# A change to a kernel

A Trainium2 kernel in raw Bass. Each change is traced through the code before it is run; then its result is given, and at the end why.

## The inputs

From the reference program:

~~~python
D_MODEL = 1024
BATCH = 1
SEQ = 256
DEPTH = 2
HEAD_DIM = 64
N_HEADS_A = D_MODEL // (2 * HEAD_DIM)
N_HEADS_B = D_MODEL // (2 * HEAD_DIM)
N_HEADS_C = D_MODEL // (2 * HEAD_DIM)
A_WIDTH = N_HEADS_A * HEAD_DIM
B_WIDTH = N_HEADS_B * HEAD_DIM
HYB_IN = 3 * A_WIDTH + 3 * B_WIDTH + N_HEADS_B
DIFF_QK = 2 * N_HEADS_C * HEAD_DIM
DIFF_V = N_HEADS_C * 2 * HEAD_DIM
D_FF = 2816
CONV_WIDTH = 3
ROPE_THETA = 10000.0
DILATED_PATTERNS = ((128, 1), (512, 4), (2048, 16))
BLOCK_Q = 128
NORM_EPS = 1e-6
SUBLN_EPS = 1e-5
N_EVEN = (DEPTH + 1) // 2
N_ODD = DEPTH // 2
CHUNK = 64
Q_BLOCK = 128
EPS = 1e-6
A_HEADS = 8
A_NOPE = 64
A_ROPE = 32
A_VDIM = 64
A_QLORA = 256
A_KVLORA = 128
B_HEADS = 4
B_DIM = 64
POOL_WINDOWS = (2, 4, 8, 16)
POOL_CH = 64
A_WIDTH_2 = A_HEADS * A_VDIM
B_WIDTH_2 = B_HEADS * B_DIM
C_WIDTH = len(POOL_WINDOWS) * POOL_CH
D_MIX = A_WIDTH_2 + B_WIDTH_2 + C_WIDTH
A_IN = A_QLORA + A_KVLORA + A_ROPE
B_IN = 3 * B_WIDTH_2
D_IN = A_IN + B_IN + C_WIDTH
def setup_inputs(seed=0):
    out = dict(first_inputs(seed))
    for name, value in second_inputs(seed + 1).items():
        if name != "x":
            out[name + "_2"] = value
    return out
def setup_inputs(seed=0):
    import zlib
    import numpy as np
    out = dict(_drawn_inputs(seed))
    spreads = {}
    factors = {'q_norm_g_2': 5.3,
     'kv_norm_g_2': 3.049,
     'final_g_2': 21.821,
     'pool_scale_2': 2.824,
     'b_group_2': 15.222}
    for name, (base, spread) in spreads.items():
        noise = np.random.default_rng([zlib.crc32(name.encode()), seed]).standard_normal(out[name].shape)
        drawn = base * np.exp(spread * noise) if base else spread * noise
        out[name] = __import__('jax').numpy.asarray(drawn.astype(out[name].dtype))
    for name, factor in factors.items():
        out[name] = (out[name] * factor).astype(out[name].dtype)
    return out
~~~

## The kernel

This version passes the check below. Parts that the changes do not touch are left out, as marked.

~~~python
import math
import numpy as np
import concourse.bass as bass
from concourse import mybir
from contextlib import ExitStack
F32 = mybir.dt.float32
F32R = mybir.dt.float32r
ALU = mybir.AluOpType
ACT = mybir.ActivationFunctionType
AX = mybir.AxisListType
P = 128
S = 256
NT = S // P
D = 1024
KT = D // P
HD = 64
# ... lines 17 to 26 left out
AHEAD = 2
NEG = -1e30
EPS = 1e-6
# ... lines 30 to 32 left out
MLA_SCALE = float(MLA_QK) ** -0.5
# ... lines 34 to 87 left out
SMALL, SMALL_N = _columns([
# ... lines 89 to 103 left out
HALVES = {False: [(0, 0), (0, 1), (1, 0), (1, 1)], True: [(0, 0), (1, 0), (0, 1), (1, 1)]}
# ... lines 105 to 109 left out
def build(nc, x, stream, router, small, const, fgain, out):
    es = ExitStack()
    with es:
        def sb(name, shape, dt=F32):
            return es.enter_context(nc.sbuf_tensor(name, shape, dt))
        def sem(name):
            return es.enter_context(nc.semaphore(name))
# ... lines 117 to 159 left out
        dT = rope_b[0:HD, :, :].rearrange("p t d -> p (t d)").rearrange("p (g s) -> p g s", g=4)
# ... lines 161 to 163 left out
        sml = sb("small_sb", [P, SMALL_N])
# ... lines 165 to 169 left out
        msq = sb("msq", [P, 16])
        cssq = sb("c_ssq", [P, 4])
        crs = sb("c_rstd", [P, 4])
        hss = sb("head_ssq", [P, 16])
        hrs = sb("head_rstd", [P, 16])
        gain_sub = sb("gain_sub", [P, 1])
        gained_ssq = sb("gained_ssq", [P, NT, 2])
        both_rstd = sb("both_rstd", [P, NT])
# ... lines 178 to 183 stand in the diff
        f_w = [s[:, i * S:(i + 1) * S] for s, i in ((spare_c, 1), (spare_c, 2), (spare_s, 0), (spare_s, 1),
                                                    (spare_c, 0), (spare_s, 2))]
        rope_flat, stick_flat = (a[:, :, :].rearrange("p t d -> p (t d)") for a in (rope_a, sT))
# ... lines 187 to 224 left out
        zero = sb("zero", [P, P], F32R)
        B = [es.enter_context(nc.psum_tensor(f"bank{i}", [P, 512], F32)) for i in range(8)]
# ... lines 227 to 233 stand in the diff
        pool_step = sem("pool_step")
        t_done, t_high, t_low = map(sem, ("t_done", "t_high_ready", "t_low_ready"))
        h_ready, bank_done = sem("h_ready"), sem("bank_done")
        dve_step, act_step = sem("dve_step"), sem("act_step")
        qk_tok_ready, qk_tr, qkT_ready, v_ready = map(sem, ("qk_tok_ready", "qk_transposed", "qkT_ready", "v_ready"))
        rows_done, fmask_ready = sem("forget_rows_done"), sem("forget_mask_ready")
        f_z, f_neg, f_ln, negc_ready = map(sem, ("forget_z_ready", "forget_neg_ready", "forget_ln_ready", "neg_c_ready"))
        s_done, nm_ready, p_ready, p_tr, pT_ready, pv_done, o_done = map(sem, (
            "scores_done", "neg_max_ready", "probs_ready", "probs_transposed", "probsT_ready", "pv_done", "o_done"))
        hss_ready, hrs_ready, lam_sum, lam_exp = map(sem, ("head_ssq_ready", "head_rstd_ready", "lam_sum", "lam_exp"))
        row_done, row_ready, gate_ready = map(sem, ("rstd_row_done", "rstd_row_ready", "gate_ready"))
        conv_init, conv_ready, silu_ready, hid_ready, g_high, g_low = map(sem, (
            "conv_init", "conv_ready", "silu_ready", "hid_ready", "hid_high_ready", "hid_low_ready"))
        m_silu, m_hid, m_tr, m_turned = map(sem, (
            "expert_silu_ready", "expert_hid_ready", "expert_hid_transposed", "expert_hid_turned"))
        zero_ready = sem("zero_ready")
        slot_in = [[sem(f"expert_part_in{i}_{half}") for half in range(2)] for i in range(SLOTS)]
        part_used = sem("expert_part_used")
        lanes_ready, place_done, pick_ready, turner_ready, spread_done, spread_ready, comb_ready, route_ready = map(sem, (
            "lanes_ready", "places_done", "pick_ready", "turner_ready", "spread_done", "spread_ready", "combine_ready",
            "route_ready"))
        tok_high_ready, tok_low_ready, gx_done, x_even, x_odd = map(sem, (
            "tok_high_ready", "tok_low_ready", "slots_gathered", "slots_even_ready", "slots_odd_ready"))
        ys_half_done, ys_high_ready, ys_ready, sc_done = map(sem, (
            "result_half_done", "result_high_ready", "result_ready", "scatter_done"))
        over_turn = [sem(f"overflow_turn{l}") for l in range(LAYERS)]
        over_in = [sem(f"overflow_chunk_in{l}") for l in range(LAYERS)]
        c_ssq_ready, c_rstd_ready, c_tok_ready, mla_group, mla_q_copied = map(sem, (
            "c_ssq_ready", "c_rstd_ready", "c_tok_ready", "mla_group_done", "mla_q_copied"))
        z_done, na_ready, nexp_ready, ln_ready, sp_ready, cum_done, d_ready, a_ready, spv_done = map(sem, (
            "stick_z_done", "stick_na_ready", "stick_exp_ready", "stick_ln_ready", "stick_sp_ready", "stick_cum_done",
            "stick_d_ready", "stick_a_ready", "stick_pv_done"))
        pool_d, pool_dT, pool_y = map(sem, ("pool_d_done", "pool_dT_ready", "pool_y_done"))
        router_in, router_high, router_low = map(sem, ("router_in", "router_high_ready", "router_low_ready"))
        r_products, r_bias = sem("router_products_done"), sem("router_bias_done")
        r_sub, r_exp, r_dif, r_exp2 = map(sem, (
            "router_sub_ready", "router_exp_ready", "router_dif_ready", "router_exp2_ready"))
        block = es.enter_context(nc.Block())
        def cs(name, a=0, b=None):
            lo, hi = CONST[name]
            return con[:, lo + a:hi if b is None else lo + b]
        def ps(name, a=0, b=None):
            lo, hi = SMALL[name]
            return sml[:, lo + a:hi if b is None else lo + b]
        ident = cs("ident")
        @block.sync
        def _(sync):
# ... lines 281 to 291 stand in the diff
            sync.dma_start(con[:, CONST_HEAD:], const[:, CONST_HEAD:]).then_inc(const_in, 16)
            sync.dma_start(fg[:, :], fgain[0]).then_inc(fg_in, 16)
            sync.dma_start(both_gain[:, :], fgain[0][0:1, :].rearrange("a (k p) -> p (a k)", p=P),
                           allow_slow_non_contiguous=True).then_inc(gain_in, 16)
# ... lines 296 to 304 left out
            def load_part(l, i):
# ... lines 306 to 316 left out
                elif at == 12:
                    sync.wait_ge(ssq_ready, 4 * (7 + 2 * l))
# ... lines 319 to 343 left out
        def _(pool):
            step = [0]
            def link(ins):
                step[0] += 1
                ins.then_inc(pool_step, 1)
                pool.wait_ge(pool_step, step[0])
            pool.wait_ge(head_in, 16)
            norm = [0]
            def rms(by_half=False, final=False, latent=False):
                order = HALVES[by_half]
                norm[0] += 1
                for t in range(NT):
                    pool.wait_ge(ssq_ready, 4 * norm[0] - 3 + order.index((t, 1)))
                    link(nc.gpsimd.tensor_scalar(msq[:, t:t + 1], ssq[:, t, 0:1], ssq[:, t, 1:2], EPS, ALU.add, ALU.add))
                    nc.gpsimd.tensor_tensor(rstd[:, t:t + 1], msq[:, t:t + 1], cs("minus_half", 0, 1), ALU.pow)\
                        .then_inc(rstd_ready, 1)
                    if final:
                        link(nc.gpsimd.tensor_scalar(eps_msq[:, t:t + 1], msq[:, t:t + 1], EPS, 0.0, ALU.mult, ALU.add))
                    if latent:
                        latent_eps(t, msq[:, t:t + 1])
# ... lines 364 to 378 stand in the diff
            pool.wait_ge(const_in, 16)
            for j in range(8):
                pool.wait_ge(hss_ready, j + 1)
                cols = slice(2 * j, 2 * j + 2)
                link(nc.gpsimd.tensor_scalar(msq[:, cols], hss[:, cols], 1.0 / P, SUB_EPS, ALU.mult, ALU.add))
                nc.gpsimd.tensor_tensor(hrs[:, cols], msq[:, cols], cs("minus_half", 0, 2), ALU.pow).then_inc(hrs_ready, 1)
            rms(True)
            rms(False, True)
            for l in range(LAYERS):
                if l:
                    pool.wait_ge(part_used, last_part(14) + 1)
                pool.dma_start(router_raw, router[l]).then_inc(router_in, 16)
                if l:
# ... lines 392 to 401 stand in the diff
                    for e in range(NE):
                        pool.wait_ge(over_turn[l], 3 + 12 * e if e else 1)
# ... lines 404 to 407 left out
        def _(act):
            step = [0]
            norm = [0]
            def link(ins):
                step[0] += 1
                ins.then_inc(act_step, 1)
                act.wait_ge(act_step, step[0])
            def split(c, off=0):
                u = c % RING
                if S_LAYER[1] <= c < S_LAYER[1] + RING:
                    act.wait_ge(part_used, last_part(RING + u) + 1)
                if c >= RING or not isinstance(off, int):
                    act.wait_ge(chunk_used, off * RING + (c - RING + 1))
                n = WIDTH.get(c, CH) // 2
                for half in range(2):
                    cols = slice(half * n, half * n + n)
                    act.wait_ge(half_in[u][half], (off + c // RING) * 16 + 16)
                    nc.scalar.activation(wh[:, u, cols], raw[:, u, cols], ACT.Copy).then_inc(w_high, 1)
            def rms(additions, by_half=False, pieces=range(4)):
                for i, (t, half) in enumerate(HALVES[by_half]):
# ... lines 428 to 434 left out
                    nc.scalar.activation(tok[:, t, cols], h[:, t, cols], ACT.Square, scale=float(D) ** -0.5,
                                         accum_out=ssq[:, t, half:half + 1]).then_inc(ssq_ready, 1)
            def squares_of_gained():
                for i, (t, half) in enumerate(HALVES[False]):
                    act.wait_ge(gained_ready, i + 1)
                    cols = slice(half * 512, half * 512 + 512)
                    nc.scalar.activation(tok[:, t, cols], v[:, t, cols], ACT.Square, scale=float(D) ** -0.5,
                                         accum_out=gained_ssq[:, t, half:half + 1]).then_inc(ssq_ready, 1)
# ... lines 443 to 458 left out
            def copy_v(c, banks, at, factor=None, norm=None):
                act.wait_ge(chunk_used, c + 1)
                if factor is not None:
                    act.wait_ge(rstd_ready, 2 * norm + 2)
                for t in range(NT):
                    scale = 1.0 if factor is None else factor[:, t:t + 1]
                    nc.scalar.activation(v[:, t, at:at + 512], B[banks + t][:, :], ACT.Copy, scale=scale).then_inc(v_ready, 1)
# ... lines 466 to 498 left out
            def plain(c0, n):
                for c in range(c0, c0 + n):
                    split(c + AHEAD)
# ... lines 502 to 539 left out
            def moe(l):
# ... lines 541 to 593 left out
                    act.wait_ge(turn_is, 3 + 12 * NE)
                if l + 1 < LAYERS:
                    split(S_LAYER[l + 1])
# ... lines 597 to 606 stand in the diff
            act.wait_ge(f_neg, 1)
            link(nc.scalar.activation(f_w[2], f_w[1], ACT.Exp))
            nc.scalar.activation(f_w[3], f_w[2], ACT.Ln, bias=1.0).then_inc(f_ln, 1)
# ... lines 610 to 612 left out
            plain(C_HYB_OUT, 3)
# ... lines 614 to 621 left out
            split(C_FFN[0] - 1 + AHEAD)
# ... lines 623 to 635 left out
            plain(C_DIFF_OUT, 3)
            ffn_high(1)
            split(C_FFN[1] - 1 + AHEAD)
            glu(1)
            for l in range(LAYERS):
                c0 = S_LAYER[l]
                factor, norm = ((both_rstd, 5), (rstd, 7))[l]
                if l == 0:
                    raw_high(t_layer(0, 0), 4, lambda k: both_gain[:, k:k + 1], c0 - 1)
                    plain(c0, 1)
                    squares_of_gained()
                    plain(c0 + 1, 1)
                else:
                    high(t_layer(l, 0), xh, lambda k: ps("norm1_g", l * KT + k, l * KT + k + 1), c0)
                    rms(5 + 2 * l)
                    plain(c0, 2)
                act.wait_ge(chunk_used, c0 + 2)
                for t in range(NT):
                    for j, (a, b) in enumerate(((0, 256), (256, 384))):
                        ins = nc.scalar.activation(c_tok[:, t, a:b], B[t][:, a:b], ACT.Square,
                                                   accum_out=cssq[:, 2 * t + j:2 * t + j + 1])
                ins.then_inc(c_ssq_ready, 1)
# ... lines 658 to 667 left out
                def mla_plain(i, at, with_v):
# ... lines 669 to 671 left out
                    for t in range(NT):
                        src = B[first + t][:, 0:512 if with_v else 384].rearrange("p (a d) -> p a d", a=4)
                        if with_v:
                            nc.scalar.activation(v[:, t, 256 * (i % 2):256 * (i % 2) + 256].rearrange("p (a d) -> p a d", a=4),
                                                 src[:, :, HD:2 * HD], ACT.Copy).then_inc(v_ready, 1)
                        nc.scalar.activation(mla_tok[i % 2][:, t, :].rearrange("p (a d) -> p a d", a=4)[:, :, 0:HD],
                                             src[:, :, 0:HD], ACT.Copy).then_inc(mla_q_copied, 1)
# ... lines 679 to 713 left out
                act.wait_ge(rstd_ready, 2 * (6 + 2 * l) + 2)
# ... lines 715 to 721 left out
        def _(dve):
            step = [0]
            tt, ts, stt = nc.vector.tensor_tensor, nc.vector.tensor_scalar, nc.vector.scalar_tensor_tensor
            def link(ins):
                step[0] += 1
                ins.then_inc(dve_step, 1)
                dve.wait_ge(dve_step, step[0])
            def split(c, off=0, halves=range(2)):
                u = c % RING
                if S_LAYER[1] <= c < S_LAYER[1] + RING:
                    dve.wait_ge(part_used, last_part(2 * RING + u) + 1)
                n = WIDTH.get(c, CH) // 2
                for half in halves:
                    cols = slice(half * n, half * n + n)
                    dve.wait_ge(w_high, off * (2 * RING) + (2 * c + half + 1))
                    tt(wl[:, u, cols], raw[:, u, cols], wh[:, u, cols].bitcast(F32), ALU.subtract).then_inc(w_low, 1)
            def plain(c0, n):
                for c in range(c0, c0 + n):
                    split(c + AHEAD)
            def normed(n):
                dve.wait_ge(rstd_ready, 2 * n + 1)
                ts(tok[:, 0, :], h[:, 0, :], rstd[:, 0:1], None, ALU.mult).then_inc(tok_ready, 1)
                dve.wait_ge(rstd_ready, 2 * n + 2)
                for half in range(2):
                    cols = slice(half * 512, half * 512 + 512)
                    ts(tok[:, 1, cols], h[:, 1, cols], rstd[:, 1:2], None, ALU.mult).then_inc(tok_ready, 1)
# ... lines 748 to 755 left out
            def rope(n, c, banks, cos, sin, norm=None):
# ... lines 757 to 761 left out
                if norm is not None:
                    dve.wait_ge(rstd_ready, 2 * norm + 2)
                for t in range(NT):
# ... lines 765 to 774 left out
                    tt(qk_tok[:, t, :], rope_a[:, t, :], rope_b[:, t, :], ALU.add).then_inc(qk_tok_ready, 1)
# ... lines 776 to 785 left out
            def attention(first, n, masks, scale, dv, diff, between=None, score_bank=0, turned_bank=6):
# ... lines 787 to 795 left out
                def probs(a):
# ... lines 797 to 801 left out
                    nc.vector.tensor_copy(prT[:, a % 2, :], B[turned_bank + a % 2][:, 0:384]).then_inc(pT_ready, 1)
                    if diff and a % 2:
                        dve.wait_ge(dve_step, step[0])
                        step[0] += 1
                        ts(rden[:, a, :], rden[:, a, :], lamb[:, 6:7], None, ALU.mult).then_inc(dve_step, 1)
# ... lines 807 to 825 left out
                def rest():
                    probs(0)
                    for a in range(n):
# ... lines 829 to 833 left out
                        if between is not None:
                            between(a)
                    dve.wait_ge(o_done, first + n)
                return start, rest
            def head_norms(a):
                if a % 2 and a >= 3:
                    j = (a - 3) // 2
                    dve.wait_ge(hrs_ready, j + 1)
                    for t in range(NT):
                        o = tok[:, t, j * P:(j + 1) * P]
                        ins = ts(o, o, hrs[:, 2 * j + t:2 * j + t + 1], None, ALU.mult)
# ... lines 845 to 847 left out
            def add_bank(t, half, c, by_rstd=False):
                if c is None:
# ... lines 850 to 854 left out
                if by_rstd:
                    stt(h[:, t, cols], B[2 * half + t][:, :], rstd[:, t:t + 1], h[:, t, cols], ALU.mult, ALU.add).then_inc(h_ready, 1)
                else:
                    tt(h[:, t, cols], h[:, t, cols], B[2 * half + t][:, :], ALU.add).then_inc(h_ready, 1)
            def out_projection(c0, between=None):
                split(c0 + AHEAD)
                split(c0 + 1 + AHEAD)
                for half in range(2):
                    add_bank(0, half, None)
                    add_bank(1, half, c0 + 2 * half + 1)
                    if half == 0:
                        between()
            def glu(l):
# ... lines 868 to 872 left out
                def tile(f, fi, u, buf):
                    w0 = sml[:, bass.ds(f + cw, 1)]
                    w1 = sml[:, bass.ds(f + (cw + FT), 1)]
                    dve.wait_ge(conv_init, fi + 1)
                    stt(conv[:, u, 1:S], gate_in[:, u, 0:S - 1], w1, conv[:, u, 1:S], ALU.mult, ALU.add)\
                        .then_inc(conv_ready, 1)
                    dve.wait_ge(conv_ready, fi * 2 + 1)
                    stt(conv[:, u, 2:S], gate_in[:, u, 0:S - 2], w0, conv[:, u, 2:S], ALU.mult, ALU.add)\
                        .then_inc(conv_ready, 1)
                    dve.wait_ge(silu_ready, fi + 1)
                    tt(hid[:, u, :], gate[:, u, :], B[4 + u][:, S:2 * S], ALU.mult).then_inc(hid_ready, 1)
# ... lines 884 to 898 stand in the diff
                        split(c + AHEAD, i * 2)
                        for u in range(2):
                            gate_times(u, c + u, i * 2)
                            if u == 0:
                                split(c + 1 + AHEAD, i * 2)
                            tile(i * 4 + (2 + 2 * j + u), i * 4 + (f0 + 2 + 2 * j + u), u, (1 + j) % 2)
                        split(c + 2 + AHEAD, i * 2)
                dve.wait_ge(rstd_ready, 4 * l + 4)
                for t, half in ((0, 0), (0, 1), (1, 0)):
                    add_bank(t, half, None, True)
            def raw_low(q, last, gain):
                split(last + AHEAD, 0, (0,))
                low(q, xl, xh, gain, range(0, 4))
                add_bank(1, 1, last, True)
                split(last + AHEAD, 0, (1,))
                low(q, xl, xh, gain, range(4, 8))
            def route(l):
                A3 = lambda j, n: rw[:, j, 0:NT * n].rearrange("p (t e) -> p t e", t=NT)
                col = lambda j: rw[:, j, 0:NT]
                wide = lambda j, n: col(j).unsqueeze(2).broadcast_to([P, NT, n])
# ... lines 919 to 921 left out
                each = lambda j, n: group(j).unsqueeze(2).broadcast_to([P, NT * NG, n])
# ... lines 923 to 929 left out
                nc.vector.tensor_copy(turner[:, :, 0:P], ident.unsqueeze(1).broadcast_to([P, NT, P]))
# ... lines 931 to 934 left out
                link(nc.vector.tensor_reduce(rl, B[0][:, 0:2 * NT * n].rearrange("p (t x n) -> p t n x", t=NT, x=2), AX.X, ALU.add))
                dve.wait_ge(rstd_ready, 2 * (6 + 2 * l) + 2)
                for t in range(NT):
                    ins = stt(rl[:, t, :], rl[:, t, :], rstd[:, t:t + 1], bias_rows, ALU.mult, ALU.add)
# ... lines 939 to 942 left out
                each_log = lambda j: A3(j, NG).unsqueeze(3).broadcast_to([P, NT, NG, EG])
# ... lines 944 to 969 left out
                nc.vector.tensor_reduce(col(12), A3(11, NG), AX.X, ALU.add).then_inc(r_dif, 1)
# ... lines 971 to 987 left out
            def picks(g):
                for t in range(NT):
                    lo = t * LANES + 4 * g
                    tt(pick[:, g % 2, t, :].rearrange("p (e j) -> p e j", e=4),
                       cs("slot", 1, CAP + 1).unsqueeze(1).broadcast_to([P, 4, CAP]),
                       pos[:, lo:lo + 4].unsqueeze(2).broadcast_to([P, 4, CAP]), ALU.is_equal).then_inc(pick_ready, 1)
            def moe(l):
# ... lines 995 to 1008 left out
                def add():
# ... lines 1010 to 1021 left out
                link(ts(f[:, 0:LANES], B[3][:, 0:LANES], float(CAP), None, ALU.is_gt))
                link(nc.vector.tensor_reduce(rw[:, 0, 0:1], f[:, 0:LANES], AX.X, ALU.max))
                lane_experts = lambda a: a.rearrange("p (j x) -> p j x", x=2)
                stt(lane_experts(share_over), pos.unsqueeze(2).broadcast_to([P, NT * LANES, 2]), float(CAP),
# ... lines 1026 to 1042 left out
                add()
                dve.wait_ge(route_ready, l + 1)
                overflow = dve.value_load(route_i[0:1, 0:1], min_val=0, max_val=1)
                with dve.If(overflow):
                    turn_is = over_turn[l]
                    nc.vector.engine_nop().then_inc(turn_is, 1)
# ... lines 1049 to 1054 left out
                    for half in range(2):
                        for t in range(NT):
                            cols = slice(half * 512, half * 512 + 512)
                            ins = tt(h[:, t, cols], h[:, t, cols], B[4 + 2 * half + t][:, :], ALU.add)
                    ins.then_inc(turn_is, 1)
                    dve.wait_ge(turn_is, 4 + 12 * NE)
                nc.vector.engine_nop().then_inc(h_ready, 4)
            def gained(n, ready):
                dve.wait_ge(fg_in, 16 * ready)
                for t in range(NT):
                    dve.wait_ge(rstd_ready, 2 * n + t + 1)
                    stt(h[:, t, :], h[:, t, :], rstd[:, t:t + 1], fg[:, :], ALU.mult, ALU.mult).then_inc(h_ready, 2)
            nc.vector.memset(zero[:, :].bitcast(F32), 0.0).then_inc(zero_ready, 1)
            nc.vector.memset(runs[:, :], 1.0)
            for t in range(NT):
                dve.wait_ge(x_in[t], 16)
# ... lines 1071 to 1080 stand in the diff
                                                    ALU.mult, ALU.add, lamb[:, j:j + 1]))
            ts(gain_sub[:, :], ps("subln"), 1.0 - LAM_INIT, None, ALU.mult).then_inc(lam_sum, 1)
            for at, n in ((0, NT * NE), (NT * NE, NT * NG)):
# ... lines 1084 to 1088 left out
            link(ts(f_w[4], f_w[0], -1.0, 0.0, ALU.mult, ALU.max))
            dve.wait_ge(f_ln, 1)
            dve.wait_ge(f_neg, 1)
            link(tt(f_w[5], f_w[4], f_w[3], ALU.add))
            link(nc.vector.memset(f_w[2], 1.0))
            nc.vector.tensor_tensor_scan(f_w[4], f_w[2], f_w[5], 0.0, ALU.mult, ALU.add)\
                .then_inc(negc_ready, 1)
            def forget_masks(first):
                for i in range(first, first + 4):
# ... lines 1098 to 1100 left out
                    tt(forget_mask[i][:, 0:P], rows[:, 0:P], cs("causal", 0, P), ALU.add)
                    tt(forget_mask[i][:, P:384], rows, cs("causal", P, 384), ALU.add).then_inc(fmask_ready, 1)
            def projections(c0, qk_first, kinds, start, between=None):
                for g in range(6):
                    c = c0 + 2 * g
                    split(c + AHEAD)
                    if g == 5:
                        start()
                    split(c + 1 + AHEAD)
                    if between is not None and g in (2, 3):
                        between(4 * (g - 2))
                    if g < 4:
                        kinds(g, qk_first + g, c + 1, 2 * (g % 2))
            def kinds0(g, n, c, banks):
                if g < 2:
                    rope(n, c, banks, *(("cos_q", "sin_q"), ("cos_k", "sin_k"))[g])
                else:
                    scaled(n, c, banks, [(0, 512, HD ** -0.5 if g == 2 else 1.0)])
            def kinds1(g, n, c, banks):
                rope(n, c, banks, *(("cos_q", "sin_q"), ("cos_k", "sin_k"))[g % 2], 2)
            start, rest = attention(0, 16, lambda a: cs("dilated") if a < 8 else forget_mask[a - 8], 1.0, HD, False)
            projections(C_HYB, 0, kinds0, start, forget_masks)
            dve.wait_ge(fmask_ready, 8)
            rest()
            nc.vector.engine_nop().then_inc(tok_ready, 2)
            low(T_L0O, xl, xh, one)
            def ffn_low(l, c0):
                gain = lambda k: ps("ffn_g", l * KT + k, l * KT + k + 1)
                q = (T_F0, T_F1)[l]
                def between():
                    split(c0 + 2 + AHEAD)
                    low(q, ffn_xl, ffn_xh, gain, range(0, 4))
                out_projection(c0, between)
                low(q, ffn_xl, ffn_xh, gain, range(4, 8))
            ffn_low(0, C_HYB_OUT)
            split(C_FFN[0] - 1 + AHEAD)
            glu(0)
            raw_low(T_L1, C_DIFF - 1, lambda k: ps("attn_g", KT + k, KT + k + 1))
            dve.wait_ge(gain_in, 16)
# ... lines 1140 to 1142 left out
            link(ts(lamb[:, 6:7], lamb[:, 5:6], -LAM_INIT, None, ALU.add))
            start, rest = attention(16, 16, lambda a: cs("causal"), 1.0, P, True, head_norms)
            projections(C_DIFF, 4, kinds1, start)
            rest()
# ... lines 1147 to 1149 left out
            split(C_FFN[1] - 1 + AHEAD)
            glu(1)
            def gained_parts(t):
                for half in range(2):
                    cols = slice(half * 512, half * 512 + 512)
                    tt(v[:, t, cols], h[:, t, cols], fg[:, cols], ALU.mult).then_inc(gained_ready, 1)
            for l in range(LAYERS):
                c0 = S_LAYER[l]
                n = 8 + 5 * l
                factor = (both_rstd, rstd)[l]
                if l == 0:
# ... lines 1161 to 1164 left out
                    plain(c0, 1)
                    gained_parts(1)
                    dve.wait_ge(rstd_ready, 10)
# ... lines 1168 to 1182 stand in the diff
                    ts(c_tok[:, t, 256:384], B[t][:, 256:384], crs[:, 2 * t + 1:2 * t + 2], None, ALU.mult)
                    kr = B[t][:, 384:416]
                    by = factor[:, t:t + 1]
                    stt(rope_a[:, t, 0:32], kr, by, cs("cos_m", 32 * t, 32 * t + 32), ALU.mult, ALU.mult)
# ... lines 1187 to 1192 stand in the diff
                    for i in range(first, first + 2):
                        dve.wait_ge(z_done, 4 * l + i + 1)
                        link(tt(zm[:, i, :], B[4 + i % 2][:, 0:384], cs("strict"), ALU.add))
                        stt(sw[:, i, :], zm[:, i, :], -1.0, zm[:, i, :], ALU.mult, ALU.min).then_inc(na_ready, 1)
                def mla_rotated(i):
                    first = MLA_BANKS[i]
                    for t in range(NT):
# ... lines 1200 to 1203 left out
                        co = cs("cos_m", 32 * t, 32 * t + 32).unsqueeze(1).broadcast_to([P, 4, 32])
                        si = cs("sin_m", 32 * t, 32 * t + 32).unsqueeze(1).broadcast_to([P, 4, 32])
# ... lines 1206 to 1208 left out
                        tt(mla_tok[i][:, t, :].rearrange("p (a d) -> p a d", a=4)[:, :, 64:96], a, b, ALU.add)\
                            .then_inc(qk_tok_ready, 1)
                def mla_shared(i):
                    for t in range(NT):
                        dve.wait_ge(mla_q_copied, 8 * l + 4 + 2 * i + t + 1)
                        nc.vector.tensor_copy(mla_tok[i][:, t, :].rearrange("p (a d) -> p a d", a=4)[:, :, 64:96],
                                              kr_tok[:, t, :].unsqueeze(1).broadcast_to([P, 4, 32]))\
# ... lines 1216 to 1220 left out
                split(c0 + 4 + AHEAD)
                split(c0 + 5 + AHEAD)
# ... lines 1223 to 1226 left out
                for i in range(4):
                    dve.wait_ge(ln_ready, 4 * l + i + 1)
                    stt(sw[:, i, :], zm[:, i, :], 0.0, sw[:, i, :], ALU.max, ALU.add).then_inc(sp_ready, 1)
# ... lines 1230 to 1233 left out
                def other_outputs(a):
                    if a == 6:
                        dve.wait_ge(pool_y, l + 1)
                        scale = ps("pool_scale", l * 256, l * 256 + 256).unsqueeze(1).broadcast_to([P, NT, 256])
# ... lines 1238 to 1240 left out
                start, rest = attention(32 + 8 * l, 8, lambda a: cs("chunked"), MLA_SCALE, HD, False, other_outputs, 2, 0)
                start()
                rest()
                nc.vector.engine_nop().then_inc(tok_ready, 2)
# ... lines 1245 to 1255 left out
        def _(pe):
# ... lines 1257 to 1311 left out
            def raw_transposes(q, additions, t, half, by_half=False):
                pe.wait_ge(h_ready, 4 * (additions - 1) + HALVES[by_half].index((t, half)) + 1)
# ... lines 1314 to 1323 left out
            def transposes(q, src, need, nk=KT, sem=None):
                pe.wait_ge(tok_ready if sem is None else sem, need)
# ... lines 1326 to 1342 left out
            def forget_rows(first):
# ... lines 1344 to 1347 left out
                for i in range(first, first + 4):
                    row = ident[0:8, i:i + 1].broadcast_to([8, P])
# ... lines 1350 to 1352 left out
            def projections(c0, n0, q, start, between=None, behind_first=None):
                for g in range(6):
# ... lines 1355 to 1361 left out
                    for j in group(c0 + 2 * g, 2, [B[b][:, :], B[b + 1][:, :]], 512, q if g == 0 else None, None,
# ... lines 1363 to 1365 left out
                        if j == 0 and g in (2, 3) and between is not None:
                            between(4 * (g - 2))
                        if j == 0 and g == 5:
# ... lines 1369 to 1375 stand in the diff
                    o = B[score_bank + a % 2]
                    q, k = operands(a)
                    for lo, hi, t in ((0, 128, 0), (128, 384, 1)):
                        ins = mm(o[:, lo:hi], q[:, t * P:(t + 1) * P], k[:, 0:hi - lo], start=True, stop=True)
                    ins.then_inc(s_done, 1)
                def turn(a):
                    pe.wait_ge(p_ready, first + a + 1)
                    if a >= 2:
                        pe.wait_ge(pT_ready, first + a - 1)
                    for j in range(3):
# ... lines 1386 to 1391 stand in the diff
                    busy(z, in_head, 256)
                    pe.wait_ge(pT_ready, first + a + 1)
                    pt = prT[:, a % 2, :]
                    mm(z[:, 0:dv], pt[:, 0:P], v_of(a, 0), start=True, stop=True)
                    mm(z[:, dv:2 * dv], pt[:, P:2 * P], v_of(a, 0), start=True, stop=False)
                    mm(z[:, dv:2 * dv], pt[:, 2 * P:3 * P], v_of(a, 1), start=False, stop=True).then_inc(pv_done, 1)
                def start():
                    scores(0)
                    scores(1)
                def rest():
                    turn(0)
                    for a in range(n):
                        if a + 2 < n:
                            scores(a + 2)
                        if between is not None:
                            between(a)
                        if a + 1 < n:
                            turn(a + 1)
                        values(a)
                    pe.wait_ge(nm_ready, first + n)
                    busy(B[score_bank], behind)
                return start, rest
# ... lines 1414 to 1435 left out
            def glu(l):
# ... lines 1437 to 1442 left out
                def first_up(c, q, additions):
# ... lines 1444 to 1455 left out
                    pe.wait_ge(rstd_ready, 4 * l + 4)
# ... lines 1457 to 1487 left out
            def moe(l):
# ... lines 1489 to 1587 left out
                mm(total, cs("ones"), chosen[1], start=False, stop=True, skip_group_check=True).then_inc(place_done, 1)
# ... lines 1589 to 1654 left out
            normed_transposes(T_L0)
            low_half(C_FB, 1)
            narrow(wh[:, C_FB, :], wl[:, C_FB, :], 8, B[2], T_L0).then_inc(chunk_used, 1)
# ... lines 1658 to 1666 stand in the diff
            def ffn_turned(q, c0, first, additions):
                def first_half():
                    for t in range(NT):
                        raw_transposes(q, additions, t, 0, True)
                out_projection(c0, first, first_half)
                raw_transposes(q, additions, 0, 1, True)
# ... lines 1673 to 1681 stand in the diff
            glu(1)
            for l in range(LAYERS):
                c0 = S_LAYER[l]
# ... lines 1685 to 1701 left out
                def stick_scores(first):
                    for i in range(first, first + 2):
# ... lines 1704 to 1706 left out
                        r = (i % 2) * HD
                        q, k = sT[r:r + HD, i // 2, :], sT[r:r + HD, 2 + i // 2, :]
                        mm(b[:, 0:S], k[:, 0:P], q, start=True, stop=True)
                        mm(b[:, S:384], k[:, P:S], q[:, P:S], start=True, stop=True).then_inc(z_done, 1)
                def stick_sums(first):
                    for i in range(first, first + 2):
# ... lines 1713 to 1716 left out
                        mm(o[:, 0:S], cs("upper"), sw[:, i, 0:S], start=True, stop=False, skip_group_check=True)
                        mm(o[:, P:S], cs("ones"), sw[:, i, S:384], start=False, stop=True, skip_group_check=True)
                        mm(o[:, S:384], cs("upper"), sw[:, i, S:384], start=True, stop=True, skip_group_check=True)\
# ... lines 1720 to 1744 left out
                pe.wait_ge(v_ready, vr + 2)
# ... lines 1746 to 1786 left out
                start, rest = attention(32 + 8 * l, 8, latent_heads, lambda a, t: v[:, t, a * HD:(a + 1) * HD], HD,
# ... lines 1788 to 1790 left out
                pe.wait_ge(v_ready, vr + 6)
# ... lines 1792 to 1872 left out
    put("inv_c", np.tile(np.array([1 / 256, 1 / 128] * 2, f), (P, 1)))
# ... lines 1874 to 1905 left out
        c0 = C_LAYER[l]
# ... lines 1907 to 1921 left out
def _small(a):
    small = np.zeros((P, SMALL_N), np.float32)
# ... lines 1924 to 1959 left out
~~~

## The check

Each version is built for the chip and then run in the instruction-level simulator with its race detector on. The run must end, and the outputs must be finite and agree with the reference within bounds. A version can fail by a data race, a semaphore race, a deadlock, NaN or inf, wrong values, a read of memory that it has not written, or a refusal by the build. The simulator fills memory that was never written with NaN and refuses most reads of bytes that still belong to an earlier tile.

## Change 1, to the kernel above

~~~diff
--- before.py
+++ after.py
@@ -178,6 +178,8 @@
         eps_msq = sb("eps_msq", [P, NT])
         eps_latent = sb("eps_latent", [P, 2 * NT])
         both_gain = sb("both_gain", [P, KT])
+        gained_msq = sb("gained_msq", [P, NT])
+        c_msq = sb("c_msq", [P, 2 * NT])
         lamb = sb("lam", [P, 8])
         lamw = rope_a[:, 0, 0:HD]
         spare_c, spare_s = (a[0:8, :, :].rearrange("p t d -> p (t d)") for a in (c_tok, sm))
@@ -227,7 +229,9 @@
         x_in = [sem(f"x_in{t}") for t in range(NT)]
         head_in, const_in, small_in, fg_in, out_done = map(sem, (
             "const_head_in", "const_in", "small_in", "fg_in", "out_done"))
-        gain_in, gained_ready = map(sem, ("gain_columns_in", "gained_ready"))
+        gain_in, gained_ready, gained_sum, c_sum_ready = map(sem, (
+            "gain_columns_in", "gained_ready", "gained_sum_ready", "c_sum_ready"))
+        eps_ready = sem("eps_latent_ready")
         half_in = [[sem(f"chunk_in{i}_{part}") for part in range(2)] for i in range(RING)]
         w_high, w_low, chunk_used = map(sem, ("w_high_ready", "w_low_ready", "chunk_used"))
         ssq_ready, rstd_ready, tok_ready = map(sem, ("ssq_ready", "rstd_ready", "tok_ready"))
@@ -281,11 +285,13 @@
             for t in range(NT):
                 sync.dma_start(h[:, t, :], x[t * P:(t + 1) * P, :]).then_inc(x_in[t], 16)
             sync.dma_start(con[:, 0:CONST_HEAD], const[:, 0:CONST_HEAD]).then_inc(head_in, 16)
+            sync.dma_start(sml[:, 0:2 * KT], small[:, 0:2 * KT]).then_inc(small_in, 16)
             n = WIDTH[C_FB] // 2
             for part in range(2):
                 sync.dma_start(raw[:, C_FB, part * n:part * n + n], stream[C_FB][:, part * n:part * n + n]).then_inc(half_in[C_FB][part], 16)
-            sync.dma_start(sml[:, :], small).then_inc(small_in, 16)
             for c in range(1, RING):
+                if c == 2:
+                    sync.dma_start(sml[:, 2 * KT:], small[:, 2 * KT:]).then_inc(small_in, 16)
                 for part in range(2):
                     cols = slice(part * CH // 2, (part + 1) * CH // 2)
                     sync.dma_start(raw[:, c, cols], stream[c][:, cols]).then_inc(half_in[c][part], 16)
@@ -364,15 +370,11 @@
             def latent_eps(t, mean):
                 link(nc.gpsimd.tensor_scalar(eps_latent[:, 2 * t:2 * t + 2], mean.broadcast_to([P, 2]), EPS, 0.0,
                                              ALU.mult, ALU.add))
+                nc.gpsimd.engine_nop().then_inc(eps_ready, 1)
             def rms_of_gained():
                 norm[0] += 1
-                for t in range(NT):
-                    pool.wait_ge(ssq_ready, 4 * norm[0] - 3 + HALVES[False].index((t, 1)))
-                    link(nc.gpsimd.tensor_scalar(msq[:, t:t + 1], gained_ssq[:, t, 0:1], gained_ssq[:, t, 1:2], 0.0, ALU.add, ALU.add))
-                    link(nc.gpsimd.tensor_tensor(msq[:, 8 + t:9 + t], msq[:, t:t + 1], eps_msq[:, t:t + 1], ALU.add))
-                    nc.gpsimd.tensor_tensor(both_rstd[:, t:t + 1], msq[:, 8 + t:9 + t], cs("minus_half", 0, 1), ALU.pow)\
-                        .then_inc(rstd_ready, 1)
-                    latent_eps(t, msq[:, 8 + t:9 + t])
+                pool.wait_ge(gained_sum, 1)
+                nc.gpsimd.tensor_tensor(both_rstd[:, :], gained_msq[:, :], cs("minus_half", 0, NT), ALU.pow).then_inc(rstd_ready, NT)
             rms()
             rms(True)
             rms()
@@ -392,10 +394,8 @@
                     rms(False, False, True)
                 else:
                     rms_of_gained()
-                pool.wait_ge(c_ssq_ready, l + 1)
-                link(nc.gpsimd.tensor_tensor(msq[:, 0:4], cssq[:, :], cs("inv_c"), ALU.mult))
-                link(nc.gpsimd.tensor_tensor(msq[:, 4:8], msq[:, 0:4], eps_latent[:, :], ALU.add))
-                nc.gpsimd.tensor_tensor(crs[:, :], msq[:, 4:8], cs("minus_half", 0, 4), ALU.pow).then_inc(c_rstd_ready, 1)
+                pool.wait_ge(c_sum_ready, l + 1)
+                nc.gpsimd.tensor_tensor(crs[:, :], c_msq[:, :], cs("minus_half", 0, 4), ALU.pow).then_inc(c_rstd_ready, 1)
                 rms(True)
                 pool.wait_ge(route_ready, l + 1)
                 with pool.If(pool.value_load(route_i[0:1, 0:1], min_val=0, max_val=1)):
@@ -597,10 +597,11 @@
                     split(S_LAYER[l + 1] + 1)
             rms(0)
             split(C_FB)
+            split(1)
             act.wait_ge(small_in, 16)
             high(T_L0, xh, lambda k: ps("attn_g", k, k + 1), 0)
-            split(1)
             split(AHEAD)
+            act.wait_ge(small_in, 32)
             act.wait_ge(chunk_used, C_FB + 1)
             nc.scalar.activation(f_w[0], B[2][0:8, 0:S], ACT.Identity,
                                  bias=sml[0:8, SMALL["b_f"][0]:SMALL["b_f"][1]]).then_inc(f_z, 1)
@@ -884,15 +885,17 @@
                     dve.wait_ge(g_high, fi + 1)
                     tt(gl[:, buf, u, :], hid[:, u, :], gh[:, buf, u, :].bitcast(F32), ALU.subtract).then_inc(g_low, 1)
                 f0 = l * FT
-                plain(c0, 1)
+                split(c0 + AHEAD, 0, (0,))
                 dve.wait_ge(row_done, l + 1)
                 nc.vector.tensor_copy(rstd_row, B[6][:, 0:S]).then_inc(row_ready, 1)
                 dve.wait_ge(row_ready, l + 1)
                 gate_times(0, c0, 0)
-                split(c0 + 1 + AHEAD)
+                split(c0 + AHEAD, 0, (1,))
                 tile(0, f0, 0, 0)
                 gate_times(1, c0 + 1, 0)
+                split(c0 + 1 + AHEAD, 0, (0,))
                 tile(1, f0 + 1, 1, 0)
+                split(c0 + 1 + AHEAD, 0, (1,))
                 with dve.Fori(0, (NFB - 1) // 2) as i:
                     for j in range(2):
                         c = c0 + 2 + 3 * j
@@ -1071,10 +1074,12 @@
             normed(0)
             split(C_FB)
             dve.wait_ge(head_in, 16)
+            split(1, 0, (0,))
             dve.wait_ge(small_in, 16)
             low(T_L0, xl, xh, lambda k: ps("attn_g", k, k + 1))
-            split(1)
+            split(1, 0, (1,))
             split(AHEAD)
+            dve.wait_ge(small_in, 32)
             for j in range(2):
                 lo = SMALL["lam"][0] + 2 * j * HD
                 link(nc.vector.tensor_tensor_reduce(lamw[:, :], sml[:, lo:lo + HD], sml[:, lo + HD:lo + 2 * HD], 1.0, 0.0,
@@ -1168,15 +1173,26 @@
                     for t in range(NT):
                         dve.wait_ge(gained_ready, 2 * t + 2)
                         ts(h[:, t, :], v[:, t, :], rstd[:, t:t + 1], None, ALU.mult).then_inc(h_ready, 2)
-                    plain(c0 + 1, 3)
+                    dve.wait_ge(ssq_ready, 24)
+                    link(tt(gained_msq[:, :], gained_ssq[:, :, 0], gained_ssq[:, :, 1], ALU.add))
+                    tt(gained_msq[:, :], gained_msq[:, :], eps_msq[:, :], ALU.add).then_inc(gained_sum, 1)
+                    plain(c0 + 1, 1)
+                    ts(eps_latent[:, :].rearrange("p (t j) -> p t j", t=NT),
+                       gained_msq[:, :].unsqueeze(2).broadcast_to([P, NT, 2]), EPS, None, ALU.mult)
                 else:
                     gain = lambda k: ps("norm1_g", l * KT + k, l * KT + k + 1)
                     split(c0)
                     low(t_layer(l, 0), xl, xh, gain, range(0, 4))
                     split(c0 + 1)
                     low(t_layer(l, 0), xl, xh, gain, range(4, 8))
-                    plain(c0, 4)
+                    plain(c0, 2)
                 dve.wait_ge(rstd_ready, 2 * (5, 7)[l] + 2)
+                if l:
+                    dve.wait_ge(eps_ready, NT)
+                dve.wait_ge(c_ssq_ready, l + 1)
+                link(tt(c_msq[:, :], cssq[:, :], cs("inv_c"), ALU.mult))
+                tt(c_msq[:, :], c_msq[:, :], eps_latent[:, :], ALU.add).then_inc(c_sum_ready, 1)
+                plain(c0 + 2, 1)
                 dve.wait_ge(c_rstd_ready, l + 1)
                 for t in range(NT):
                     ts(c_tok[:, t, 0:256], B[t][:, 0:256], crs[:, 2 * t:2 * t + 1], None, ALU.mult)
@@ -1187,6 +1203,7 @@
                     stt(rope_b[:, t, 0:16], kr[:, 16:32], by, cs("sin_m", 32 * t, 32 * t + 16), ALU.mult, ALU.mult)
                     link(stt(rope_b[:, t, 16:32], kr[:, 0:16], by, cs("sin_m", 32 * t + 16, 32 * t + 32), ALU.mult, ALU.mult))
                     tt(kr_tok[:, t, :], rope_a[:, t, 0:32], rope_b[:, t, 0:32], ALU.add).then_inc(c_tok_ready, 1)
+                plain(c0 + 3, 1)
                 scaled(n, c0 + 3, 2, [(0, 256, HD ** -0.5), (256, 512, 1.0)], factor)
                 low(t_layer(l, 1), cl, ch, lambda k: ps("c_g", l * 3 + k, l * 3 + k + 1))
                 def stick_masked(first):
@@ -1369,7 +1386,8 @@
                             pe.wait_ge(qkT_ready, 2 * (n0 + 4))
                             pe.wait_ge(v_ready, n0 + 2)
                             start()
-            def attention(first, n, operands, v_of, dv, between=None, score_bank=0, turned_bank=6, in_head=0, behind=0):
+            def attention(first, n, operands, v_of, dv, between=None, score_bank=0, turned_bank=6, in_head=0, behind=0,
+                          values_in=None):
                 def scores(a):
                     if a >= 2:
                         pe.wait_ge(nm_ready, first + a - 1)
@@ -1386,6 +1404,8 @@
                         ins = nc.tensor.transpose(B[turned_bank + a % 2][:, j * P:(j + 1) * P], pr[:, a % 2, j * P:(j + 1) * P], ident)
                     ins.then_inc(p_tr, 1)
                 def values(a):
+                    if values_in is not None and a % (n // 2) == 0:
+                        pe.wait_ge(v_ready, values_in + 2 * (a // (n // 2)))
                     if a >= 2:
                         pe.wait_ge(o_done, first + a - 1)
                     z = B[4 + a % 2]
@@ -1658,9 +1678,9 @@
             def head_rows(a):
                 r = (a % 2) * HD
                 return qT[r:r + HD, a // 2, :], kT[r:r + HD, a // 2, :]
-            start, rest = attention(0, 16, head_rows, lambda a, t: v[:, t, a * HD:(a + 1) * HD], HD, behind=3)
+            start, rest = attention(0, 16, head_rows, lambda a, t: v[:, t, a * HD:(a + 1) * HD], HD, in_head=1,
+                                    behind=3, values_in=2)
             projections(C_HYB, 0, None, start, forget_rows)
-            pe.wait_ge(v_ready, 4)
             rest()
             pe.wait_ge(const_in, 16)
             transposes(T_L0O, tok, tokens_ready())
@@ -1673,9 +1693,8 @@
             ffn_turned(T_F0, C_HYB_OUT, T_L0O, 1)
             glu(0)
             start, rest = attention(16, 16, head_rows, lambda a, t: v[:, t, (a // 2) * P:(a // 2 + 1) * P], P,
-                                    behind=10)
+                                    in_head=1, behind=10, values_in=6)
             projections(C_DIFF, 4, T_L1, start, None, lambda: second_half(T_L1, 2))
-            pe.wait_ge(v_ready, 8)
             rest()
             transposes(T_L1O, tok, tokens_ready())
             ffn_turned(T_F1, C_DIFF_OUT, T_L1O, 3)
~~~

### Trace

1. The hunks in order:
   - New SBUF `gained_msq` [P,2] and `c_msq` [P,4].
   - New semaphores `gained_sum`, `c_sum_ready`, `eps_ready`.
   - Sync: the single `small` load becomes two, columns `0:2*KT` early and `2*KT:` at c == 2, both on `small_in`.
   - Pool: `latent_eps` signals `eps_ready`; `rms_of_gained` keeps only the power; the latent sums leave Pool.
   - ACT and DVE: `split(1)` moves ahead of the gain reads; waits for `small_in` 16 and later 32.
   - DVE `glu`: prologue splits cut into halves.
   - DVE layer loop: `gained_msq`, `eps_latent` and `c_msq` computed there; splits spread out.
   - PE: `values_in` waits inside `values`, `in_head=1`, two outer `v_ready` waits removed.

2. Space and shapes. The growth is 8 + 16 bytes per partition, too small to need a sum. `c_msq` [P,4] matches `cssq` and `inv_c` (4 columns). `gained_ssq[:, :, 0]` is [P,2], as is `gained_msq`. `cs("minus_half", 0, NT)` is within the 4 columns already used. Every Pool operand is SBUF. These close.

3. The small load. Sync issues `sml[:, 0:2 * KT]` with `.then_inc(small_in, 16)`, the two C_FB halves, the two halves of chunk 1, then `sml[:, 2 * KT:]` with `.then_inc(small_in, 16)`. The printed lines place no wait on sync between the two. Both DMAs can be in flight together, and each posts up to sixteen separate +1 increments.

4. Can `act.wait_ge(small_in, 16)` be met by anything but the first load? The Trainium skill's DMA page says that completion is not FIFO per issuing engine, and that two in-flight DMAs sharing one semaphore can satisfy a lower threshold with a mixture of their increments. With 10 from the first load and 6 from the second, the count is 16 while columns of `0:2*KT` are outstanding. Sharing the SP queue alone does not close this.

5. Does a consumer's progress hold back the second load? The c loop begins at 1 and issues first-ring loads; nothing printed waits on `small_in`, ACT or DVE before c == 2. So the increments of load two are unordered with the waits at 16 on ACT and on DVE. After them `high(T_L0, ...)` and `low(T_L0, ...)` read `ps("attn_g", ...)`. The later waits for 32 need both complete totals and are sound. Elsewhere the kernel gives some separately awaited loads their own semaphores: `x_in[t]`, `head_in` against `const_in`, `half_in[u][half]`. The suspicion stands, if nothing that ACT or DVE has waited for before shows the first load landed: a wait that different increments can meet.

6. `split(1)` order. ACT now issues splits C_FB, 1, then `high`, then AHEAD. DVE issues C_FB, first half of 1, `low`, second half of 1, AHEAD. DVE's wait is `2 * c + half + 1`: 3 and 4 for chunk 1. ACT produces these before `high`, so no cycle appears here.

7. `glu` prologue: `split(c0 + AHEAD, 0, (0,))` and later `(1,)` keep halves in ascending order, as do those of `c0 + 1 + AHEAD`. The total of `w_low` increments before the loop is unchanged. `gate_times` has left-out lines; no cycle is shown by the printed ones.

8. `eps_msq`. Pool's `rms(False, True)` is the fifth norm. For t = 1 it issues the power with `.then_inc(rstd_ready, 1)`, taking the count to 10, and only afterwards `link(... eps_msq[:, t:t + 1] ...)`. Previously Pool itself read `eps_msq`, after the link. Now DVE reads it in `tt(gained_msq[:, :], gained_msq[:, :], eps_msq[:, :], ALU.add)`. Its waits include `rstd_ready` 10, `gained_ready`, and `ssq_ready` 24.

9. Do those waits imply that Pool's column 1 write is done? `rstd_ready` 10 precedes that write. `gained_ready` comes from DVE. `ssq_ready` 21 to 24 comes from ACT's `squares_of_gained`, which waits on `gained_ready`. None printed goes through Pool's link. `eps_ready` comes only from `latent_eps`, and is awaited only for l = 1. Column 0 is ordered, because its link finishes before Pool continues to t = 1. Column 1 is a cross-engine access that no printed line orders: a second fault, a data race.

10. `gained_msq` on DVE. The final add increments `gained_sum`, and DVE never waits for it. `plain(c0 + 1, 1)` issues two subtracts with waits on ACT's `w_high`, then `ts(eps_latent..., gained_msq...)` reads it. The Vector page of the Trainium skill measured that one intervening DVE op removes the stale read on the chip, but treats the same-engine dependence as needing a semaphore. This is a weaker data-race candidate.

11. `eps_latent` for l = 0: written by `ts`, followed by `link(tt(c_msq...))`, whose completion is awaited, then read. In a strict FIFO the later completion covers the earlier write. For l = 1, Pool calls `latent_eps` twice, each with a linked write before its nop, so `eps_ready` 2 covers all four columns. Both close.

12. Pool progress: `gained_sum` 1 follows `ssq_ready` 24, which ACT reaches without Pool's `both_rstd`. The power then adds NT = 2, carrying `rstd_ready` to 12, and DVE's `2 * 5 + 2` is 12. `c_sum_ready` is incremented once per layer, matching `l + 1`. No deadlock appears.

13. Attention waits. For `values_in=2` and n = 16, a = 0 waits for `v_ready` 2 and a = 8 for 4. `values_in=6` gives 6 and 8. The old totals 4 and 8 are still awaited before the second half of the heads. `in_head` is passed to `busy`, whose body is left out, so bank occupancy cannot be settled.

14. Ranking: the `small_in` mixture would be met at the very start of the run. The `eps_msq` race comes much later, after the fifth norm. The forecast is a semaphore race on `small_in`, with a data race the alternative should the detector treat loads of one queue as ordered.

Verdict before the run: it fails with a semaphore race (chance of passing: 6 in 100).

### Result

The version failed with a data race.

~~~text
RaceCondition: Single-core race (core 0)
READ(eps_msq) without proper synchronization with prior op WRITE(eps_msq) which is Pool instruction #43, but this READ is only synchronized with Pool instructions through #42.
Prior Instruction I-1258 :  PL TensorScalarPtr out=[dt.float32@eps_msq_set+1:[[2, 128], [1, 1]]] in=[dt.float32@msq_set+1:[[16, 128], [1, 1]], 0.000001, 0] op0=AluOpType.mult reverse0=False op1=AluOpType.add reverse1=False apply_transpose=False is_tensor_scalar_addr=False is_scalar_tensor_tensor=False is_tensor_tensor_scan=False negate_second_output=False  update:S[pool_step]++1
Current Instruction I-4811 : DVE TensorTensor wait:S[dve_step]>=60 out=[dt.float32@gained_msq_set:[[2, 128], [1, 2]]] in=[dt.float32@gained_msq_set:[[2, 128], [1, 2]], dt.float32@eps_msq_set:[[2, 128], [1, 2]]] op=AluOpType.add  update:S[gained_sum_ready]++1
~~~

## Trying a fix

Steps 8 and 9 found this race: Pool #43 writes column 1 of `eps_msq`, while the sum in DVE I-4811 is ordered only through #42, the power. Moving the write before the power cures it. Step 10 gives one further gap mended here, `gained_msq`; the second `small` load also gets a semaphore of its own.

~~~diff
--- before.py
+++ after.py
@@ -233,4 +233,5 @@
             "gain_columns_in", "gained_ready", "gained_sum_ready", "c_sum_ready"))
         eps_ready = sem("eps_latent_ready")
+        small_rest_in = sem("small_rest_in")
         half_in = [[sem(f"chunk_in{i}_{part}") for part in range(2)] for i in range(RING)]
         w_high, w_low, chunk_used = map(sem, ("w_high_ready", "w_low_ready", "chunk_used"))
@@ -292,5 +293,5 @@
             for c in range(1, RING):
                 if c == 2:
-                    sync.dma_start(sml[:, 2 * KT:], small[:, 2 * KT:]).then_inc(small_in, 16)
+                    sync.dma_start(sml[:, 2 * KT:], small[:, 2 * KT:]).then_inc(small_rest_in, 16)
                 for part in range(2):
                     cols = slice(part * CH // 2, (part + 1) * CH // 2)
@@ -362,8 +363,8 @@
                     pool.wait_ge(ssq_ready, 4 * norm[0] - 3 + order.index((t, 1)))
                     link(nc.gpsimd.tensor_scalar(msq[:, t:t + 1], ssq[:, t, 0:1], ssq[:, t, 1:2], EPS, ALU.add, ALU.add))
+                    if final:
+                        link(nc.gpsimd.tensor_scalar(eps_msq[:, t:t + 1], msq[:, t:t + 1], EPS, 0.0, ALU.mult, ALU.add))
                     nc.gpsimd.tensor_tensor(rstd[:, t:t + 1], msq[:, t:t + 1], cs("minus_half", 0, 1), ALU.pow)\
                         .then_inc(rstd_ready, 1)
-                    if final:
-                        link(nc.gpsimd.tensor_scalar(eps_msq[:, t:t + 1], msq[:, t:t + 1], EPS, 0.0, ALU.mult, ALU.add))
                     if latent:
                         latent_eps(t, msq[:, t:t + 1])
@@ -602,5 +603,5 @@
             high(T_L0, xh, lambda k: ps("attn_g", k, k + 1), 0)
             split(AHEAD)
-            act.wait_ge(small_in, 32)
+            act.wait_ge(small_rest_in, 16)
             act.wait_ge(chunk_used, C_FB + 1)
             nc.scalar.activation(f_w[0], B[2][0:8, 0:S], ACT.Identity,
@@ -1080,5 +1081,5 @@
             split(1, 0, (1,))
             split(AHEAD)
-            dve.wait_ge(small_in, 32)
+            dve.wait_ge(small_rest_in, 16)
             for j in range(2):
                 lo = SMALL["lam"][0] + 2 * j * HD
@@ -1178,4 +1179,5 @@
                     tt(gained_msq[:, :], gained_msq[:, :], eps_msq[:, :], ALU.add).then_inc(gained_sum, 1)
                     plain(c0 + 1, 1)
+                    dve.wait_ge(gained_sum, 1)
                     ts(eps_latent[:, :].rearrange("p (t j) -> p t j", t=NT),
                        gained_msq[:, :].unsqueeze(2).broadcast_to([P, NT, 2]), EPS, None, ALU.mult)
~~~

The linked `eps_msq` write now completes before the power that raises `rstd_ready` to 10, and DVE already waits for 10. The wait on `gained_sum` closes the read of `gained_msq`, and each part of the small load has its own count. One semaphore is added, and no wait forms a cycle in the printed lines. The main risk is a hidden fault around `in_head=1`, because the body of `busy` is left out; passing is more likely than not. Chance of passing: 73 in 100.

The patched version passed the check.

The run confirms the patch as a whole; it was not run on a chip. It cures the reported race: the awaited `eps_msq` write now stands before the power that raises `rstd_ready`. In exchange, each power of the fifth norm starts only after the `eps_msq` write of its own column. The wait on `gained_sum` and the separate count for the second small load were not tested alone, so neither is proven necessary to the check.

## Why change 1 failed

The rule, from the message and the code: a read on another engine must be ordered after the write, for example by a semaphore increment that the write itself raises on completion, or that a later instruction of the writing compute engine's in-order queue raises on completion. The four `cssq` writes of ACT are covered in the second way, by the one `ins.then_inc(c_ssq_ready, 1)` on the last of them. Before the change Pool did this add itself, after `link` had waited on `pool_step`.

A chip has the same gap: the Trainium skill's overview calls unsynced concurrent access to the same memory a real hazard. DVE's work before the read makes a stale value improbable; that was not run there.

The trace in hindsight. Steps 8 and 9 reached the exact pair, column 1 included. Step 14 went wrong: it put `small_in` first because it comes earlier in the run. An early place in the run does not make a suspicion the gap that the check reports.

In steps 3 to 5 the increments of the second load are ordered neither after the waits at 16 nor after the increments of the first load, since a DMA may be spread over several engines; but the steps leave out that ACT and DVE reach those waits only behind the first chunk loads, which sync issued on the same queue after the first `small` load. The failing run reached the read of `eps_msq`, past both waits at 16 in DVE's and ACT's programs, and reported no `small_in` race before it. That settles nothing about the chip.

The patched version also supplies the wait that step 10 found missing before the `gained_msq` read. Whether the checker would have refused that read without it was not run. Step 11's reasoning on `eps_latent` for l = 0 stands: the patched version leaves that write without a `link` of its own and passed.

To carry over. When a read moves from the engine that wrote the data to another engine, find which semaphore increment follows the completion of that exact write, since one raised by an earlier instruction of the writer (here `rstd_ready`) does not cover it.
